# A change to a kernel

A Trainium2 kernel in raw Bass. Each change is traced through the code before it is run; then its result is given, and at the end why.

## The inputs

From the reference program:

~~~python
D_MODEL = 1024
BATCH = 1
SEQ = 256
DEPTH = 2
EPS = 1e-6
ROPE_THETA = 500000.0
Q_BLOCK = 128
D_FF = 2816
NEG_BIG = -1e30
FORCE_SCORE = 1e9
A_HEADS = 6
A_Q_RANK = 192
A_KV_RANK = 128
A_NOPE = 64
A_ROPE = 32
A_V = 64
B_HEADS = 6
B_KV_GROUPS = 2
B_HPG = B_HEADS // B_KV_GROUPS
B_DH = 64
B_ROT = B_DH // 4
CMP_LEN = 32
CMP_STRIDE = 16
SLC_LEN = 64
SLC_TOPN = 16
WINDOW = 512
C_HEADS = 4
C_DH = 32
C_ROT = C_DH // 4
MIX_WIDTH = A_HEADS * A_V + B_HEADS * B_DH + C_HEADS * 2 * C_DH
A_COLS = A_Q_RANK + A_KV_RANK + A_ROPE
B_COLS = B_HEADS * B_DH + 6 * B_KV_GROUPS * B_DH + 3 * B_HEADS
C_COLS = 3 * C_HEADS * 2 * C_DH
IN_COLS = A_COLS + B_COLS + C_COLS
DEPTH_2 = 1
D_MIX = 2 * D_MODEL
D_SSD = D_MIX // 2
D_SC = D_MIX - D_SSD
SSD_HEADDIM = 64
SSD_HEADS = D_SSD // SSD_HEADDIM
SSD_GROUPS = 4
SSD_HPG = SSD_HEADS // SSD_GROUPS
SSD_STATE = 128
SSD_CONV = 4
D_XBC = D_SSD + 2 * SSD_GROUPS * SSD_STATE
CHUNK = 128
SC_GROUPS = 16
SC_CONV = 3
N_META = 16
TOP_K = 2
def setup_inputs(seed=0):
    out = dict(first_inputs(seed))
    for name, value in second_inputs(seed + 1).items():
        if name != "x":
            out[name + "_2"] = value
    return out
def setup_inputs(seed=0):
    import zlib
    import numpy as np
    out = dict(_drawn_inputs(seed))
    spreads = {}
    factors = {'mla_q_norm': 6.252,
     'mla_kv_norm': 6.299,
     'nsa_pe_k': 5.56,
     'diff_sub_norm': 3.485,
     'ssd_conv_b_2': 2.965,
     'ssd_norm_2': 3.706,
     'sc_norm_2': 3.328,
     'norm_ffn_2': 3.145,
     'router_group_b_2': 4.363,
     'router_expert_b_2': 4.185,
     'norm_final_2': 2.833}
    for name, (base, spread) in spreads.items():
        noise = np.random.default_rng([zlib.crc32(name.encode()), seed]).standard_normal(out[name].shape)
        drawn = base * np.exp(spread * noise) if base else spread * noise
        out[name] = jnp.asarray(drawn.astype(out[name].dtype))
    for name, factor in factors.items():
        out[name] = (out[name] * factor).astype(out[name].dtype)
    return out
~~~

## The kernel

This version passes the check below. Parts that the changes do not touch are left out, as marked.

~~~python
from contextlib import ExitStack
import numpy as np
import concourse.bass as bass
from concourse import mybir
F32 = mybir.dt.float32
F32R = mybir.dt.float32r
BF16 = mybir.dt.bfloat16
I32 = mybir.dt.int32
ALU = mybir.AluOpType
ACT = mybir.ActivationFunctionType
AX = mybir.AxisListType.X
P = 128
D = 1024
KT = D // P
T = 256
META = 16
TT = T + META
FF = 2816
EPS = 1e-6
NEG = -1e30
UNIT = 2048
# ... lines 22 to 39 left out
DE = 512
# ... lines 41 to 49 left out
K_ID = _take(128)
K_ONE = _take(128)
# ... lines 52 to 58 left out
K_INV = _take(3)
# ... lines 60 to 64 left out
K_COLS = _off
def constants():
# ... lines 67 to 96 left out
class Marks:
    def __init__(self, sem, names):
        self.sem, self.names, self.next = sem, list(names), 0
    def inc(self, name):
        assert self.names[self.next % len(self.names)] == name, (name, self.names[self.next % len(self.names)])
        self.next += 1
        return 1
    def at(self, name, round_=0):
        return round_ * len(self.names) + (self.names.index(name) + 1)
def build(nc, a, out):
    ctx = ExitStack()
    with ctx:
        def sb(name, shape, dt=F32):
            return ctx.enter_context(nc.sbuf_tensor(name, shape, dt))
        def sem(name):
            return ctx.enter_context(nc.semaphore(name))
        raw = [sb(f"unit_raw{i}", [P, UNIT]) for i in range(3)]
        high = [sb(f"unit_high{i}", [P, UNIT], F32R) for i in range(3)]
        low = [sb(f"unit_low{i}", [P, UNIT], F32R) for i in range(3)]
        X = sb("X", [P, KT, TT])
        TMP = sb("TMP", [P, KT, TT])
        UH = sb("UH", [P, KT, TT], F32R)
        UL = sb("UL", [P, KT, TT], F32R)
# ... lines 120 to 124 left out
        HL = sb("HL", [P, 2, TT], F32R)
        K = sb("K", [P, K_COLS])
        GC = sb("GC", [P, 96])
        CW = sb("CW", [P, 104])
        eps = sb("eps", [P, 1])
        quarter = sb("quarter", [P, 1])
# ... lines 131 to 138 left out
        RSC = sb("RSC", [P, 2])
# ... lines 140 to 147 left out
        psum = ctx.enter_context(nc.psum_tensor("psum", [P, 8, 512], F32))
        parts = {"one": arena, "two": arena, "moe": arena}
        def own(part, name, shape, dt=F32):
# ... lines 151 to 158 left out
        ARG = own("one", "ARG", [P, 3, T])
        COS = own("one", "COS", [P, 3, T])
        SIN = own("one", "SIN", [P, 3, T])
        PROJ_AT = parts["one"]
        PROJ = own("one", "PROJ", [P, 18, T])
# ... lines 164 to 166 left out
        ROT = own("one", "ROT", [P, 10, T])
        U2H = nc.alloc_sbuf_tensor_at("U2H", [P, KT, T], F32R, offset=PROJ_AT)
        U2L = nc.alloc_sbuf_tensor_at("U2L", [P, KT, T], F32R, offset=ROT_AT)
        RTMP = own("one", "RTMP", [P, 512])
# ... lines 171 to 191 left out
        SUMS = own("one", "SUMS", [P, HEADS, 2])
# ... lines 193 to 211 left out
        XIN = PROJ[:, 0:8, :].rearrange("p k t -> p (k t)").rearrange("p (t d) -> p t d", t=2)
# ... lines 213 to 236 left out
        DTX = own("two", "DTX", [P, 8, 48])
# ... lines 238 to 275 left out
        assert parts["moe"] <= XS_AT
        OTOK = TMP[:, :, :].rearrange("p k t -> p (k t)")[:, 0:2 * D].rearrange("p (t d) -> p t d", t=2)
        unit_loaded = [sem(f"unit_loaded{i}") for i in range(3)]
        unit_high = sem("unit_high_ready")
        unit_low = sem("unit_low_ready")
        unit_used = sem("unit_used")
        consts_in = sem("consts_in")
        identity_in = sem("identity_in")
# ... lines 284 to 290 stand in the diff
        bank_done = sem("mlp_bank_done")
        squares = sem("norm_squares")
        summed = sem("norm_summed")
# ... lines 294 to 296 left out
        u_high = sem("norm_u_high")
        u_low = sem("norm_u_low")
        gate_scaled = sem("mlp_gate_scaled")
        silu = sem("mlp_silu")
        h_ready = sem("mlp_h")
# ... lines 302 to 308 stand in the diff
        raw_loaded = [sem(f"expert_raw_loaded{i}") for i in range(8)]
        out_ready = sem("out_ready")
        out_done = sem("out_done")
# ... lines 312 to 317 left out
        G_BANK, U_BANK, G_BANK_1, U_BANK_1 = 4, 5, 7, 6
        def used(g, c):
            return 3 * g + (c + 4)
        def load(sp, g, c, *pieces):
            s = c % 3
            sp.wait_ge(unit_low, 3 * g + (c + 1))
            for dst, src in pieces:
                sp.dma_start(dst, src).then_inc(unit_loaded[s], 64 // len(pieces))
        def split_high(act, g, c, w=UNIT):
            s = c % 3
            act.wait_ge(unit_loaded[s], 64 * g + 64 * (c // 3 + 1))
            act.wait_ge(unit_used, 3 * g + (c + 1))
            act.activation(high[s][:, 0:w], raw[s][:, 0:w], ACT.Copy).then_inc(unit_high, 1)
        def split_low(dve, g, c, w=UNIT):
            s = c % 3
            dve.wait_ge(unit_high, 3 * g + (c + 1))
            dve.tensor_tensor(low[s][:, 0:w], raw[s][:, 0:w], high[s][:, 0:w].bitcast(F32),
                              ALU.subtract).then_inc(unit_low, 1)
        def unit_ready(pe, g, c):
            pe.wait_ge(unit_low, 3 * g + (c + 4))
        def mm3(pe, dst, wh, wl, xh, xl, start, stop):
            pe.matmul(dst, wh, xh, start=start, stop=False, skip_group_check=True)
            pe.matmul(dst, wh, xl, start=False, stop=False, skip_group_check=True)
            return pe.matmul(dst, wl, xh, start=False, stop=stop, skip_group_check=True)
        SEQ = slice(META, TT)
        CASTS = ((id_b, K_ID), (tri_b, K_TRI), (one_b, K_ONE), (maskT_b, K_MASKT))
        U1 = UH[:, :, SEQ], UL[:, :, SEQ]
        U2 = U2H[:, :, :], U2L[:, :, :]
        def late_fold(dve, i):
            dve.wait_ge(squares, 2 * i + 2)
            dve.tensor_tensor(TMP[:, 0:4, SEQ], TMP[:, 0:4, SEQ], TMP[:, 4:8, SEQ], ALU.add)
            dve.drain()
            dve.tensor_tensor(TMP[:, 0:2, SEQ], TMP[:, 0:2, SEQ], TMP[:, 2:4, SEQ], ALU.add)
# ... lines 351 to 357 stand in the diff
            for j in range(4):
                act.wait_ge(x_ready, 4 * i + (j + 1))
                for k in (2 * j, 2 * j + 1):
                    ins = act.activation(u[0][:, k, :], X[:, k, SEQ], ACT.Copy, scale=gain(k))
                ins.then_inc(u_high, 1)
            if unit is not None:
                split_high(act, *unit)
            for half in range(2):
                k = slice(4 * half, 4 * half + 4)
                act.activation(TMP[:, k, SEQ], X[:, k, SEQ], ACT.Square).then_inc(squares, 1)
        def late_std_act(act, i):
            act.wait_ge(stat, i + 1)
            act.activation(STD[:, SEQ], psum[:, 6, SEQ], ACT.Sqrt, scale=1.0 / D, bias=eps[:, :]).then_inc(std, 1)
        def late_low(dve, i, j, gain, u=U1):
            dve.wait_ge(u_high, 4 * i + (j + 1))
            for k in (2 * j, 2 * j + 1):
                ins = dve.scalar_tensor_tensor(out=u[1][:, k, :], in0=X[:, k, SEQ], scalar=gain(k), in1=u[0][:, k, :].bitcast(F32),
                                               op0=ALU.mult, op1=ALU.subtract)
            ins.then_inc(u_low, 1)
        def late_rstd(dve, i):
            dve.wait_ge(std, i + 1)
            dve.reciprocal(RSTD[:, SEQ], STD[:, SEQ])
            dve.drain()
# ... lines 381 to 395 stand in the diff
                    up_units(wu, g + it, c0, it)
# ... lines 397 to 415 stand in the diff
                    w = slice(k * 256 + m * P, k * 256 + m * P + P)
                    mm = mm3(pe, psum[:, bank, m * T:(m + 1) * T], high[s][:, w], low[s][:, w],
                             u[0][:, k, :], u[1][:, k, :], start=(n == 0), stop=(k == KT - 1))
                mm.then_inc(unit_used, 1)
            def down(g_, c, it, first, last=False):
                s = c % 3
                hh, hl = (HH_LAST, HL_LAST) if last else (HH, HL)
                unit_ready(pe, g_, c)
                pe.wait_ge(h_low, f * STEPS + it + 1)
                for d in range(KT):
                    for m in range(2):
                        w = slice(m * D + d * P, m * D + d * P + P)
                        mm = mm3(pe, psum[:, d // 2, (d % 2) * T:(d % 2 + 1) * T], high[s][:, w], low[s][:, w],
                                 hh[:, m, 0:T], hl[:, m, 0:T], start=(first and d % 2 == 0 and m == 0), stop=True)
                    if last and d % 2 and d < KT - 1:
                        mm.then_inc(bank_done, 1)
                mm.then_inc(unit_used, 1)
            def step(g_, c, it):
                pe.wait_ge(gate_scaled, f * STEPS + it)
# ... lines 435 to 442 stand in the diff
            down(g, c0 + 4, 0, True)
            with pe.Fori(2, STEPS) as it:
# ... lines 445 to 458 stand in the diff
            silu_step(g, c0, 0)
            high_step(0)
# ... lines 461 to 472 stand in the diff
                split_high(act, g + it, c0 + 1)
                silu_step(g + it, c0 - 1, it)
                split_high(act, g + it, c0 + 2)
# ... lines 476 to 481 stand in the diff
            split_high(act, g, c0 + MLP_UNITS - 1)
            high_step(last, HH_LAST)
            split_high(act, g, c0 + MLP_UNITS)
        def mlp_dve(dve, f, i, g, c0, vectors=False):
            def gate(g_, c, bank=G_BANK):
                dve.wait_ge(unit_used, used(g_, c))
                dve.tensor_tensor(SG[:, :, 0:T], two(psum[:, bank, :]), RSTD2, ALU.mult).then_inc(gate_scaled, 1)
            def product(g_, c, it, first=False, bank=U_BANK):
# ... lines 490 to 492 left out
                dve.wait_ge(unit_used, used(g_, c))
# ... lines 494 to 512 left out
            split_low(dve, g, c0 + 6)
            low_step(1)
            if vectors:
                dve.wait_ge(start_act, 1)
                dve.tensor_tensor(GG[:, :], GC[:, 48:56], GC[:, 56:64], ALU.mult)
                dve.tensor_tensor(GFE[:, :], GC[:, 48:56], GC[:, 48:56], ALU.mult)
                dve.tensor_copy(GNEXT[:, 0:KT], GC[:, 8:16])
# ... lines 520 to 525 stand in the diff
            with dve.Fori(2, STEPS - 1) as it:
                split_low(dve, g + it, c0 + 1)
                gate(g + it, c0 - 1)
                split_low(dve, g + it, c0 + 2)
                product(g + it, c0, it)
                split_low(dve, g + it, c0 + 3)
# ... lines 532 to 539 left out
        def mlp_residual(dve, f, g, c, i=None, gain=None):
            for j in range(4):
                if j < 3:
                    dve.wait_ge(bank_done, 3 * f + (j + 1))
                else:
                    dve.wait_ge(unit_used, used(g, c))
                dve.scalar_tensor_tensor(out=X[:, 2 * j:2 * j + 2, SEQ], in0=two(psum[:, j, :]), scalar=0.5,
                                         in1=X[:, 2 * j:2 * j + 2, SEQ], op0=ALU.mult, op1=ALU.add).then_inc(x_ready, 1)
# ... lines 548 to 564 left out
        pe_marks = Marks(sem("mixer_pe"), ["stat", "uq0", "uq1", "uq2", "nope", "mla_v", "s0", "s1",
# ... lines 566 to 574 left out
        act_marks = Marks(sem("mixer_act"), ["sq", "std", "lam", "uq0", "uq1", "uq2", "nope", "mla_v", "e0", "e1", "h1e", "pt0", "pt1", "e2",
# ... lines 576 to 580 left out
        dve_marks = Marks(sem("mixer_dve"), ["p0", "p1", "cqn", "lam_in", "p2", "p3", "kpe", "rot1", "rot0", "p4", "ra", "blocks", "p5",
# ... lines 582 to 588 left out
        pool_marks = Marks(sem("mixer_pool"), ["cos0", "cos1", "qcos", "cos2", "cos3", "cos4"])
# ... lines 590 to 594 left out
        ROTS = [(slice(QB0, QB1 + 1), slice(0, 2), 1), (slice(QB2, KC + 1), slice(2, 4), 1),
# ... lines 596 to 603 left out
        OUT_WIDTH = [len(tiles) * D for tiles in OUT_TILES]
# ... lines 605 to 608 left out
        def head_of(h):
            if h < 6:
                return QA[:, h, :], KA[:, h, :], VA, h * 64, C_A
            if h < 14:
                n, s = divmod(h - 6, 2)
                rows = slice((n % 2) * 64 + s * 32, (n % 2) * 64 + s * 32 + 32)
# ... lines 615 to 617 left out
            rows = slice(gq * 64, gq * 64 + 64)
            return ROT[rows, j, :], ROT[rows, R_KS + kind, :], VB, kind * 128 + gq * 64, C_NSA
        def small_loads(sp, l, group):
# ... lines 621 to 623 left out
            with nc.allow_non_contiguous_dma(reason="small vectors"):
# ... lines 625 to 644 left out
                first, last = ((0, 3), (3, 4), (4, 5), (5, len(transfers)))[group]
                for dst, src in transfers[first:last]:
                    sp.dma_start(dst, src).then_inc(small_in, 16)
        SMALLS = 18
        def mixer_sp(sp, l, g):
            rows = bass.ds(l * D, D)
# ... lines 651 to 656 left out
            def swap(n):
                dst, (tiles, _, table) = SWAP[n], ROTS[n]
                src = PROJ[:, tiles, :]
# ... lines 660 to 664 left out
                for x1, x2 in halves_:
                    sp.dma_start(dst[x1], src[x2]).then_inc(swapped[n], 16)
                    sp.dma_start(dst[x2], src[x1]).then_inc(swapped[n], 16)
            def stacks(n, src):
                for gq in range(2):
                    r = slice(gq * 64, gq * 64 + 64)
                    sp.dma_start(STACK[0:64, n, gq, :], src[r, :]).then_inc(stacks_in[n], 16)
                    sp.dma_start(STACK[64:128, n, gq, 0:T - 1], src[r, 1:T]).then_inc(stacks_in[n], 16)
            x1, x2 = slice(64, 80), slice(80, 96)
# ... lines 674 to 680 left out
            for j, (first, second) in enumerate(((B_KC, B_KC + P), (C_Q, C_Q + P), (C_Q + 256, C_Q + 384), (C_Q + 512, C_Q + 640),
                                                 (B_KC + 256, B_KC + 512), (B_KC + 384, B_KC + 640))):
                c = C1 + 3 + j
                if j == 3:
                    sp.wait_ge(DM.sem, DM.at("p0", l))
                    sp.dma_start(KX[x1], PROJ[x2, CQ1, :]).then_inc(key_swapped, 16)
                    sp.dma_start(KX[x2], PROJ[x1, CQ1, :]).then_inc(key_swapped, 16)
                elif j == 5:
# ... lines 689 to 694 left out
                    sp.dma_start(QX[x1], QA[x2, :, :]).then_inc(query_swapped, 16)
# ... lines 696 to 703 left out
            for u, tiles in enumerate(OUT_TILES):
                c = C2 + u
                dst = raw[c % 3][:, 0:OUT_WIDTH[u]].rearrange("p (a d) -> p a d", d=D)
# ... lines 707 to 717 left out
        def mixer_pe(pe, l, g, i):
# ... lines 719 to 751 left out
            def unit(j):
                first_half(j)
                second_half(j)
            def score(h, t):
                q, k, _, _, _ = head_of(h)
# ... lines 757 to 779 left out
            def values(h):
# ... lines 781 to 783 left out
                _, _, v, c, _ = head_of(h)
# ... lines 785 to 904 left out
            for n in range(6):
                for gq in range(2):
                    rows = slice(gq * 64, gq * 64 + 64)
# ... lines 908 to 990 left out
        def mixer_act(act, l, g):
            def high_of(n):
                split_high(act, g, C1 + n, UNIT if n < PROJ_UNITS else OUT_WIDTH[n - PROJ_UNITS] if n < PROJ_UNITS + OUT_UNITS else UNIT)
            def weights(h):
                act.wait_ge(DM.sem, DM.at(f"m{h}", l))
                for t, (c0, c1) in enumerate(((0, P), (P, 3 * P))):
                    ins = act.activation(PROB[:, h % 4, c0:c1], PROB[:, h % 4, c0:c1], ACT.Exp, bias=MX[:, h % 4, t:t + 1],
                                         scale=-1.0, accum_out=SUMS[:, h, t:t + 1])
# ... lines 999 to 1002 left out
            def token_values(j, mark, col):
                act.wait_ge(unit_used, used(g, C1 + j))
                for t in range(2):
                    ins = act.activation(VB[:, t, col:col + 256], psum[:, PROJ_BANK[j], t * 256:t * 256 + 256], ACT.Copy,
                                         scale=RSC[:, t:t + 1])
# ... lines 1008 to 1052 left out
            for gq in range(2):
                rows = slice(gq * 64, gq * 64 + 64)
# ... lines 1055 to 1127 left out
        def mixer_dve(dve, l, g, i):
# ... lines 1129 to 1134 left out
            def rotated(n):
                _, tiles, table = ROTS[n]
# ... lines 1137 to 1141 left out
            def maxima(h):
# ... lines 1143 to 1145 left out
                for t, (c0, c1, m0) in enumerate(((0, P, K_MASK.start), (P, 3 * P, K_ZERO.start))):
                    ins = dve.tensor_tensor_reduce(out=PROB[:, h % 4, c0:c1], in0=psum[:, b, c0:c1], in1=K[:, m0:K_MASK.stop],
                                                   scale=-head_of(h)[4], scalar=3e38, op0=ALU.add, op1=ALU.min,
# ... lines 1149 to 1174 left out
            def evacuate(p):
# ... lines 1176 to 1186 left out
                _, n = sparse_of(2 * p)
# ... lines 1188 to 1433 left out
        L_B = {1: (4, 5, 6, 4), 2: (7, 4, 5, 7)}
# ... lines 1435 to 1718 left out
        def hybrid_act(act):
# ... lines 1720 to 1781 left out
            def decay_exp(n, gq):
                act.wait_ge(QM.sem, QM.at(f"l{n}{gq}"))
                for r in range(4):
                    h = gq * 4 + r
                    ins = act.activation(MT[:, h, :], psum[:, L_B[n][gq], r * P:(r + 1) * P], ACT.Exp,
                                         bias=DTX[:, 3, n * 16 + h:n * 16 + h + 1])
# ... lines 1788 to 2094 left out
        def hybrid_pool(pool):
# ... lines 2096 to 2104 left out
            _, dt, dA, e, s1, s2, p, neg = (DTX[:, n, :] for n in (0, 1, 2, 3, 4, 5, 6, 7))
# ... lines 2106 to 2151 left out
        GROUPS, PER_GROUP = 4, 4
# ... lines 2153 to 2168 left out
        G_B, U_B, Y_B, T_B, W_B = 0, 1, 2, 4, 7
# ... lines 2170 to 2203 left out
        def expert_load(sp, group, j, kind, u):
            e = unit_of(j, kind, u)
            s = (e + 3) % RAWS
            if kind < 2:
                w = a[("expert_w_gate_2", "expert_w_up_2")[kind]]
                row = group * (PER_GROUP * D) + (j * D + u * 512)
                dst, src = raw_x[s][:, :].rearrange("p (k f) -> p k f", k=4), w[bass.ds(row, 512), :]
            else:
                row = group * (PER_GROUP * DE) + (j * DE + u * 256)
                dst, src = raw_x[s][:, :].rearrange("p (k f) -> p k f", k=2), a["expert_w_down_2"][bass.ds(row, 256), :]
# ... lines 2214 to 2422 left out
        def expert_pe(pe):
# ... lines 2424 to 2430 left out
            def projection(bank, g, j, kind, q, first=False):
                for u in range(2):
                    if first and j == 1 and kind == 0 and u == 1:
                        slot_weights()
                    e = unit_of(j, kind, u)
                    s = e % SPLITS
                    if e < 2:
                        pe.wait_ge(ug_low, 2 * q + (u + 1))
                    pe.wait_ge(unit_low, 3 * g + (EU + e + 4))
                    for kk in range(4):
                        k = 4 * u + kk
                        w = slice(kk * 512, kk * 512 + 512)
                        pe.matmul(psum[:, bank, :], UH[:, k, 0:P], high_x[s][:, w], start=(k == 0), stop=False)
                        pe.matmul(psum[:, bank, :], UL[:, k, 0:P], high_x[s][:, w], start=False, stop=False)
                        mm = pe.matmul(psum[:, bank, :], UH[:, k, 0:P], low_x[s][:, w], start=False, stop=(k == KT - 1))
                    mm.then_inc(unit_used, 1)
# ... lines 2447 to 2451 left out
            def down(g, j, q, more):
                pe.wait_ge(h_low, (4 * q + (EB + j)) + 1)
                hh, hl = last_h(j, more)
                for u in range(2):
# ... lines 2456 to 2459 left out
                    pe.wait_ge(unit_low, 3 * g + (EU + e + 4))
                    for half in range(2):
                        dst = psum[:, Y_B + half, :]
                        for kk in range(2):
                            m = 2 * u + kk
                            first, final = j == 0 and m == 0, j == 3 and m == 3
# ... lines 2466 to 2471 left out
                    mm.then_inc(unit_used, 1)
# ... lines 2473 to 2496 left out
        def expert_act(act):
            def high_step(j, q, more):
                act.wait_ge(h_trans, 4 * q + (j + 1))
                act.activation(last_h(j, more)[0], psum[:, T_B, :].rearrange("p (m s) -> p m s", m=4), ACT.Copy).then_inc(h_high, 1)
            def silu_step(j, q, g):
                if j:
                    act.wait_ge(h_ready, 4 * q + (EB + j))
                act.wait_ge(unit_used, used(g, EU + unit_of(j, 0, 1)))
# ... lines 2505 to 2507 left out
            def one_pass(q, more, first=False):
# ... lines 2509 to 2527 left out
                act.activation(YTH[:, 0:512], psum[:, Y_B, :], ACT.Copy).then_inc(y_high, 1)
                act.wait_ge(unit_used, used(g, EU + unit_of(3, 2, 1)))
                act.activation(YTH[:, 512:D], psum[:, Y_B + 1, :], ACT.Copy).then_inc(y_high, 1)
# ... lines 2531 to 2538 left out
            for n in range(2):
# ... lines 2540 to 2542 left out
                act.activation(RS[:, 2 + n:3 + n], SS[:, n, 0:1], ACT.Sqrt, scale=1.0 / D, bias=eps[:, :]).then_inc(final_sq, 1)
        def expert_dve(dve):
# ... lines 2545 to 2549 left out
            def product(g, j, q):
                dve.wait_ge(silu, (4 * q + (EB + j)) + 1)
                dve.wait_ge(unit_used, used(g, EU + unit_of(j, 1, 1)))
# ... lines 2553 to 2555 left out
            def one_pass(q, more, first=False):
# ... lines 2557 to 2592 left out
                for half in range(2):
                    cols = slice(half * 512, half * 512 + 512)
                    dve.wait_ge(y_high, 2 * q + (half + 1))
                    dve.tensor_tensor(YTL[:, cols], psum[:, Y_B + half, :], YTH[:, cols].bitcast(F32), ALU.subtract).then_inc(y_low, 1)
# ... lines 2597 to 2618 left out
        POS_I = nc.alloc_sbuf_tensor_at("POS_I", [P, T], I32, offset=parts["one"])
        TWO_PI = 6.283185307179586
        PI_1 = 6.28125
        PI_2 = float(np.float32(round((TWO_PI - PI_1) * 2 ** 20) / 2 ** 20))
        PI_3 = TWO_PI - PI_1 - PI_2
        ROUND = 12582912.0
# ... lines 2625 to 2635 stand in the diff
            sp.dma_start(METAN[0:META, :], a["meta_tokens_2"]).then_inc(small2_in, 16)
            sp.dma_start(WDT[:, :, :], a["w_in_2"][:, DT0:DT0 + 16].rearrange("(k p) f -> p k f", p=P)).then_inc(small2_in, 16)
            for n, name in enumerate(("dt_bias_2", "A_log_2", "D_skip_2")):
                sp.dma_start(ROWS2[:, n, :], a[name].to_broadcast([P, 16])).then_inc(small2_in, 16)
            sp.dma_start(WR[:, :, 0:4], a["router_group_w_2"].rearrange("(k p) f -> p k f", p=P)).then_inc(small2_in, 16)
# ... lines 2641 to 2719 stand in the diff
        def _(sp):
# ... lines 2721 to 2727 stand in the diff
            hybrid_sp(sp)
            expert_sp(sp)
# ... lines 2730 to 2735 left out
        @block.tensor
        def _(pe):
# ... lines 2738 to 2744 stand in the diff
            router_pe(pe)
            expert_pe(pe)
# ... lines 2747 to 2756 stand in the diff
                late_std_act(act, 3 * l + 1)
                mixer_act(act, l, g)
                split_high(act, g, C3 + 1)
                late_norm_act(act, 3 * l + 2, layer_gain(32, l), U2)
                mlp_act(act, 2 * l + 1, 3 * l + 2, g, C3)
                late_norm_act(act, 3 * l + 3, next_gain(l), unit=(g, LAYER_UNITS + 1))
            hybrid_act(act)
            router_act(act)
            expert_act(act)
# ... lines 2766 to 2775 stand in the diff
                mlp_residual(dve, 2 * l, g, C1 - 1, 3 * l + 1, layer_gain(16, l))
                split_low(dve, g, C1 + 1)
                late_fold(dve, 3 * l + 1)
                split_low(dve, g, C1 + 2)
# ... lines 2780 to 2783 left out
                split_low(dve, g, LAYER_UNITS + 1)
            hybrid_dve(dve)
            router_dve(dve)
# ... lines 2787 to 2792 stand in the diff
            hybrid_pool(pool)
STACKED = {"ffn1_wg": 0, "ffn1_wu": 0, "ffn1_wd": 0, "ffn2_wg": 0, "ffn2_wu": 0, "ffn2_wd": 0, "w_in": 0, "w_out": 0,
           "mla_w_uq": 0, "mla_w_ukv": 0, "nsa_phi_k1": 0, "nsa_phi_v1": 0, "nsa_phi_k2": 0, "nsa_phi_v2": 0,
           "w_in_2": 0, "w_out_2": 0, "router_group_w_2": 0, "router_expert_w_2": 0, "x": 0}
TILED = ("ffn1_norm", "mix_norm", "ffn2_norm", "norm_mix_2", "norm_ffn_2", "ssd_norm_2",
# ... lines 2798 to 2833 left out
~~~

## The check

Each version is built for the chip and then run in the instruction-level simulator with its race detector on. The run must end, and the outputs must be finite and agree with the reference within bounds. A version can fail by a data race, a semaphore race, a deadlock, NaN or inf, wrong values, a read of memory that it has not written, or a refusal by the build. The simulator fills memory that was never written with NaN and refuses most reads of bytes that still belong to an earlier tile.

## Change 1, to the kernel above

~~~diff
--- before.py
+++ after.py
@@ -284,7 +284,6 @@
         angles_in = sem("angles_in")
         tables = sem("rotation_tables")
         vectors_in = sem("vectors_in")
-        inputs_in = sem("inputs_in")
         small_in = sem("small_weights_in")
         small2_in = sem("small_weights_2_in")
         x_ready = sem("x_ready")
@@ -302,7 +301,17 @@
         h_high = sem("mlp_h_high")
         h_low = sem("mlp_h_low")
         start_pe, start_act, start_dve = (sem(f"start_{e}") for e in ("pe", "act", "dve"))
-        SM = Marks(start_dve, ["zeros", "angles"])
+        SM = Marks(start_dve, ["unread", "zeros"])
+        TM = Marks(start_pe, ["x0", "gain", "x1", "x2", "x3", "vectors"])
+        angles = sem("rotation_angles")
+        ones_in = sem("ones_in")
+        gain_in = sem("first_gain_in")
+        slice_in = [sem(f"input_slice_in_{j}") for j in range(4)]
+        gate_in = [sem(f"first_gate_in_{j}") for j in range(4)]
+        up_in = [sem(f"first_up_in_{h}") for h in range(2)]
+        first_gain = sem("first_gain_ready")
+        first_high = sem("first_pieces_high")
+        first_low = sem("first_pieces_low")
         residual = sem("hybrid_residual")
         ssd_over = sem("hybrid_scan_over")
         gains_in = sem("gain_rows_in")
@@ -351,7 +360,7 @@
             dve.drain()
             dve.tensor_tensor(TMP[:, 0, SEQ], TMP[:, 0, SEQ], TMP[:, 1, SEQ], ALU.add).then_inc(summed, 1)
         def late_norm_pe(pe, i):
-            pe.wait_ge(consts_in, 32)
+            pe.wait_ge(ones_in, 16)
             pe.wait_ge(summed, i + 1)
             pe.matmul(psum[:, 6, SEQ], K[:, K_ONE], TMP[:, 0, SEQ], start=True, stop=True).then_inc(stat, 1)
         def late_norm_act(act, i, gain, u=U1, unit=None):
@@ -381,15 +390,16 @@
         def two(ap):
             return ap.rearrange("p (m t) -> p m t", m=2)
         RSTD2 = RSTD[:, SEQ].unsqueeze(1).to_broadcast([P, 2, T])
-        def mlp_sp(sp, l, g, c0, wg, wu, wd, small=False):
+        def mlp_sp(sp, l, g, c0, wg, wu, wd, small=False, opened=False):
             def up_units(w, g_, c, it):
                 load(sp, g_, c, (raw[c % 3][:, :].rearrange("p (k f) -> p k f", k=KT),
                                  w[bass.ds(l * D, D), bass.ds(it * 256, 256)].rearrange("(k p) f -> p k f", p=P)))
             def down_unit(g_, c, it):
                 load(sp, g_, c, (raw[c % 3][:, :].rearrange("p (a d) -> p a d", a=2),
                                  wd[bass.ds(l * FF + it * 256, 256), :].rearrange("(a p) d -> p a d", p=P)))
-            up_units(wg, g, c0, 0)
-            up_units(wu, g, c0 + 1, 0)
+            if not opened:
+                up_units(wg, g, c0, 0)
+                up_units(wu, g, c0 + 1, 0)
             def steps(a_, b_):
                 with sp.Fori(a_, b_) as it:
                     up_units(wg, g + it, c0 - 1, it)
@@ -397,19 +407,29 @@
                     down_unit(g + it, c0 + 1, it - 1)
             if small:
                 for n in range(4):
-                    steps(1 + 2 * n, 3 + 2 * n)
+                    if opened and n == 0:
+                        up_units(wg, g + 1, c0 - 1, 1)
+                        vectors_sp(sp)
+                        up_units(wu, g + 1, c0, 1)
+                        down_unit(g + 1, c0 + 1, 0)
+                        constants_sp(sp)
+                        steps(2, 3)
+                    else:
+                        steps(1 + 2 * n, 3 + 2 * n)
                     small_loads(sp, l, n)
                 steps(9, STEPS)
             else:
                 steps(1, STEPS)
             down_unit(g, c0 + MLP_UNITS - 1, STEPS - 1)
-        def mlp_pe(pe, f, i, g, c0, u=U1):
+        def mlp_pe(pe, f, i, g, c0, u=U1, opened=False):
             def projection(bank, g_, c, first, norm=False):
                 s = c % 3
                 unit_ready(pe, g_, c)
                 for n in range(2 * KT):
                     k, m = (n // 2, n % 2) if first else (n % KT, n // KT)
                     if norm and n == KT:
+                        if opened:
+                            pe.wait_ge(start_act, 1)
                         late_norm_pe(pe, i)
                     if first and n % 4 == 0:
                         pe.wait_ge(u_low, 4 * i + (k // 2 + 1))
@@ -435,8 +455,9 @@
                 projection(G_BANK, g_, c, False)
                 pe.wait_ge(h_ready, f * STEPS + it)
                 projection(U_BANK, g_, c + 1, False)
-            projection(G_BANK, g, c0, True)
-            projection(U_BANK, g, c0 + 1, False)
+            if not opened:
+                projection(G_BANK, g, c0, True)
+                projection(U_BANK, g, c0 + 1, False)
             projection(G_BANK_1, g, c0 + 2, False, norm=True)
             pe.wait_ge(std, i + 1)
             projection(U_BANK_1, g, c0 + 3, False)
@@ -445,14 +466,22 @@
                 step(g + it, c0 - 1, it)
                 down(g + it, c0 + 1, it - 1, False)
             down(g, c0 + MLP_UNITS - 1, STEPS - 1, False, last=True)
-        def mlp_act(act, f, i, g, c0, trig=False):
+        def mlp_act(act, f, i, g, c0, trig=False, opened=False):
             def silu_step(g_, c, it):
                 act.wait_ge(gate_scaled, f * STEPS + it + 1)
                 act.activation(SG[:, :, 0:T], SG[:, :, 0:T], ACT.Silu).then_inc(silu, 1)
             def high_step(it, dst=HH):
                 act.wait_ge(h_ready, f * STEPS + it + 1)
                 act.activation(dst[:, :, 0:T], H[:, :, 0:T], ACT.Copy).then_inc(h_high, 1)
+            def rotation_tables():
+                act.wait_ge(angles, 1)
+                act.activation(COS[:, :, :], ARG[:, :, :], ACT.Abs)
+                act.activation(SIN[:, :, :], ARG[:, :, :], ACT.Sin)
+                act.drain()
+                act.activation(COS[:, :, :], COS[:, :, :], ACT.Sin, scale=-1.0, bias=quarter[:, :]).then_inc(tables, 1)
             split_high(act, g, c0 + 2)
+            if opened:
+                vectors_act(act)
             split_high(act, g, c0 + 3)
             split_high(act, g, c0 + 4)
             late_std_act(act, i)
@@ -461,12 +490,8 @@
             silu_step(g, c0 + 2, 1)
             split_high(act, g, c0 + 5)
             split_high(act, g, c0 + 6)
-            if trig:
-                act.wait_ge(start_dve, SM.at("angles"))
-                act.activation(COS[:, :, :], ARG[:, :, :], ACT.Abs)
-                act.activation(SIN[:, :, :], ARG[:, :, :], ACT.Sin)
-                act.drain()
-                act.activation(COS[:, :, :], COS[:, :, :], ACT.Sin, scale=-1.0, bias=quarter[:, :]).then_inc(tables, 1)
+            if trig and not opened:
+                rotation_tables()
             act.wait_ge(unit_used, used(g, c0 + 4))
             high_step(1)
             with act.Fori(2, STEPS - 1) as it:
@@ -476,6 +501,8 @@
                 split_high(act, g + it, c0 + 3)
                 act.wait_ge(unit_used, used(g + it, c0 + 1))
                 high_step(it)
+            if trig and opened:
+                rotation_tables()
             last = STEPS - 1
             split_high(act, g, c0 + 3 * last + 1)
             silu_step(g, c0 + 3 * last - 1, last)
@@ -520,6 +547,7 @@
                 dve.tensor_tensor(GNEXT[:, KT:2 * KT], GC[:, 48:56], GC[:, 56:64], ALU.mult)
                 dve.drain()
                 dve.tensor_scalar(GFE[:, :], GFE[:, :], EPS, None, ALU.add)
+                dve.wait_ge(ones_in, 16)
                 dve.wait_ge(consts_in, 32)
                 for dst, src in CASTS:
                     dve.tensor_copy(dst[:, :], K[:, src])
@@ -2625,11 +2653,35 @@
         GAINS = [("ffn1_norm", 16), ("mix_norm", 16), ("ffn2_norm", 16), ("final_norm", 8), ("norm_mix_2", 8),
                  ("norm_ffn_2", 8), ("ssd_norm_2", 8), ("sc_norm_2", 8)]
         TAPS = [("ssd_conv_w_2", 64), ("ssd_conv_b_2", 16), ("sc_conv_w_2", 24)]
+        def gate_piece(j):
+            return raw[0][:, 512 * j:512 * j + 512], a["ffn1_wg"][256 * j:256 * j + 256, 0:256].rearrange("(k p) f -> p k f", p=P)
+        def up_half(h):
+            return raw[1][:, 1024 * h:1024 * h + 1024], a["ffn1_wu"][512 * h:512 * h + 512, 0:256].rearrange("(k p) f -> p k f", p=P)
         def start_sp(sp):
+            sp.nop().then_inc(unit_loaded[0], 64)
+            sp.nop().then_inc(unit_loaded[1], 64)
+            x = a["x"].rearrange("(t p) d -> p t d", p=P)
+            for j in range(4):
+                f = slice(256 * j, 256 * j + 256)
+                sp.dma_start(XIN[:, :, f], x[:, :, f]).then_inc(slice_in[j], 16)
+                if j == 0:
+                    sp.dma_start(PROJ[0:16, 12, 0:P], a["ffn1_norm"]).then_inc(gain_in, 16)
+            for h in range(2):
+                dst, src = up_half(h)
+                sp.dma_start(dst.rearrange("p (k f) -> p k f", k=4), src).then_inc(up_in[h], 16)
+        def vectors_sp(sp):
+            sp.dma_start(K[:, K_ONE], a["constants"][:, K_ONE]).then_inc(ones_in, 16)
+            for tile, rows in ((12, GAINS), (13, TAPS)):
+                row = 0
+                for name, n in rows:
+                    if name != "ffn1_norm":
+                        sp.dma_start(PROJ[row:row + n, tile, 0:P], a[name]).then_inc(vectors_in, 16)
+                    row += n
             sp.dma_start(K[:, K_INV], a["constants"][:, K_INV]).then_inc(angles_in, 16)
             sp.dma_start(POS_I[:, :], a["positions"].to_broadcast([P, T])).then_inc(angles_in, 16)
-            sp.dma_start(K[:, K_ID], a["constants"][:, K_ID]).then_inc(identity_in, 16)
-            sp.dma_start(XIN, a["x"].rearrange("(t p) d -> p t d", p=P)).then_inc(inputs_in, 16)
+        def constants_sp(sp):
+            for part in (slice(K_ONE.stop, K_INV.start), slice(K_INV.stop, K_COLS)):
+                sp.dma_start(K[:, part], a["constants"][:, part]).then_inc(consts_in, 16)
         SMALLS2 = 9
         def start_small_sp(sp):
             sp.wait_ge(mixer_free, LAYERS + 1)
@@ -2641,79 +2693,154 @@
             sp.dma_start(WR[:, :, 4:20], a["router_expert_w_2"].rearrange("(k p) f -> p k f", p=P)).then_inc(small2_in, 16)
             sp.dma_start(RB20[:, 0:4], a["router_group_b_2"].to_broadcast([P, 4])).then_inc(small2_in, 16)
             sp.dma_start(RB20[:, 4:20], a["router_expert_b_2"].to_broadcast([P, 16])).then_inc(small2_in, 16)
+        def turned_input(k):
+            return psum[:, k // 2, (k % 2) * T:(k % 2) * T + T]
         def start_pe_program(pe):
             pe.nop().then_inc(unit_used, 3)
+            pe.wait_ge(start_dve, SM.at("unread"))
+            for _ in range(14):
+                pe.matmul(psum[:, 7, 0:T], HL[:, 0, 0:P], HL[:, 0, 0:T], start=True, stop=True, skip_group_check=True)
+            def turn(j):
+                pe.wait_ge(slice_in[j], 16)
+                for k in (2 * j, 2 * j + 1):
+                    for t in range(2):
+                        mm = pe.transpose(turned_input(k)[:, t * P:t * P + P], XIN[:, t, k * P:k * P + P], K[:, K_ID])
+                mm.then_inc(start_pe, TM.inc(f"x{j}"))
+            def gate_part(j):
+                parts = [(k, m, slice(k * 256 + m * P, k * 256 + m * P + P), psum[:, G_BANK, m * T:(m + 1) * T])
+                         for k in (2 * j, 2 * j + 1) for m in range(2)]
+                pe.wait_ge(u_high, j + 1)
+                if j < 3:
+                    pe.wait_ge(first_high, j + 1)
+                else:
+                    pe.wait_ge(unit_high, 1)
+                for k, m, w, dst in parts:
+                    pe.matmul(dst, high[0][:, w], UH[:, k, SEQ], start=(k == 0 and m == 0), stop=False, skip_group_check=True)
+                pe.wait_ge(u_low, j + 1)
+                for k, m, w, dst in parts:
+                    pe.matmul(dst, high[0][:, w], UL[:, k, SEQ], start=False, stop=False, skip_group_check=True)
+                if j < 3:
+                    pe.wait_ge(first_low, j + 1)
+                else:
+                    unit_ready(pe, 0, 0)
+                for k, m, w, dst in parts:
+                    mm = pe.matmul(dst, low[0][:, w], UH[:, k, SEQ], start=False, stop=(k == KT - 1), skip_group_check=True)
+                return mm
             pe.wait_ge(identity_in, 16)
-            pe.wait_ge(inputs_in, 16)
-            for k in range(KT):
-                for t in range(2):
-                    mm = pe.transpose(psum[:, 1 + k // 2, (k % 2) * T + t * P:(k % 2) * T + t * P + P], XIN[:, t, k * P:k * P + P], K[:, K_ID])
-                if k % 4 == 3:
-                    mm.then_inc(start_pe, 1)
-            pe.wait_ge(vectors_in, 16 * (len(GAINS) + len(TAPS)))
-            pe.transpose(psum[:, 0, 0:88], PROJ[0:88, 12, 0:P], K[0:88, 0:88])
-            pe.transpose(psum[:, 0, P:P + 104], PROJ[0:104, 13, 0:P], K[0:104, 0:104]).then_inc(start_pe, 1)
-            for n in range(4):
-                pe.matmul(psum[:, 7, :], K[:, K_ID], XIN[:, 0, 0:512], start=True, stop=True, skip_group_check=True)
+            turn(0)
+            pe.wait_ge(gain_in, 16)
+            pe.transpose(psum[:, 6, 0:16], PROJ[0:16, 12, 0:P], K[0:16, 0:16]).then_inc(start_pe, TM.inc("gain"))
+            turn(1)
+            gate_part(0)
+            turn(2)
+            gate_part(1)
+            turn(3)
+            gate_part(2)
+            gate_part(3).then_inc(unit_used, 1)
+            for h in range(2):
+                if h == 0:
+                    pe.wait_ge(first_low, 4)
+                else:
+                    unit_ready(pe, 0, 1)
+                for m in range(2):
+                    for k in range(4 * h, 4 * h + 4):
+                        w = slice(k * 256 + m * P, k * 256 + m * P + P)
+                        mm = mm3(pe, psum[:, U_BANK, m * T:(m + 1) * T], high[1][:, w], low[1][:, w], UH[:, k, SEQ], UL[:, k, SEQ],
+                                 start=(h == 0 and m == 0 and k == 0), stop=(k == KT - 1))
+            mm.then_inc(unit_used, 1)
+            pe.wait_ge(vectors_in, 16 * (len(GAINS) + len(TAPS) - 1))
+            pe.transpose(psum[:, 6, 0:88], PROJ[0:88, 12, 0:P], K[0:88, 0:88])
+            pe.transpose(psum[:, 6, P:P + 104], PROJ[0:104, 13, 0:P], K[0:104, 0:104]).then_inc(start_pe, TM.inc("vectors"))
         def start_act_program(act):
-            row = 0
-            for name, n in GAINS:
-                act.dma_start(PROJ[row:row + n, 12, 0:P], a[name]).then_inc(vectors_in, 16)
-                row += n
-            row = 0
-            for name, n in TAPS:
-                act.dma_start(PROJ[row:row + n, 13, 0:P], a[name]).then_inc(vectors_in, 16)
-                row += n
+            act.dma_start(K[:, K_ID], a["constants"][:, K_ID]).then_inc(identity_in, 16)
+            for j in range(4):
+                dst, src = gate_piece(j)
+                act.dma_start(dst.rearrange("p (k f) -> p k f", k=2), src).then_inc(gate_in[j], 16)
             act.wait_ge(start_dve, SM.at("zeros"))
             act.activation(STD[:, 0:1], eps[:, :], ACT.Copy, scale=eps[:, :])
-            act.wait_ge(start_pe, 1)
+            act.wait_ge(start_pe, TM.at("gain"))
+            act.activation(GC[:, 0:16], psum[:, 6, 0:16], ACT.Copy).then_inc(first_gain, 1)
+            act.drain()
+            for j in range(4):
+                act.wait_ge(start_pe, TM.at(f"x{j}"))
+                for k in (2 * j, 2 * j + 1):
+                    ins = act.activation(UH[:, k, SEQ], turned_input(k), ACT.Copy, scale=GC[:, k:k + 1])
+                ins.then_inc(u_high, 1)
+                act.wait_ge(gate_in[j], 16)
+                w = slice(512 * j, 512 * j + 512)
+                act.activation(high[0][:, w], raw[0][:, w], ACT.Copy).then_inc(first_high if j < 3 else unit_high, 1)
             for j in range(2):
-                act.activation(X[:, 2 * j:2 * j + 2, SEQ], two(psum[:, 1 + j, :]), ACT.Copy).then_inc(x_ready, 1)
-            split_high(act, 0, 0)
-            for part in (slice(K_ID.stop, K_INV.start), slice(K_INV.stop, K_COLS)):
-                act.dma_start(K[:, part], a["constants"][:, part]).then_inc(consts_in, 16)
-            act.wait_ge(start_pe, 3)
-            act.activation(GC[:, 0:88], psum[:, 0, 0:88], ACT.Copy)
-            act.activation(CW[:, :], psum[:, 0, P:P + 104], ACT.Copy).then_inc(start_act, 1)
+                act.activation(X[:, 2 * j:2 * j + 2, SEQ], two(psum[:, j, :]), ACT.Copy).then_inc(x_ready, 1)
+            for h in range(2):
+                act.wait_ge(up_in[h], 16)
+                w = slice(1024 * h, 1024 * h + 1024)
+                act.activation(high[1][:, w], raw[1][:, w], ACT.Copy).then_inc(first_high if h == 0 else unit_high, 1)
+                j = 2 + h
+                act.activation(X[:, 2 * j:2 * j + 2, SEQ], two(psum[:, j, :]), ACT.Copy).then_inc(x_ready, 1)
+            for half in range(2):
+                k = slice(4 * half, 4 * half + 4)
+                act.activation(TMP[:, k, SEQ], psum[:, 2 * half:2 * half + 2, :].rearrange("p b (k t) -> p (b k) t", k=2), ACT.Square)\
+                   .then_inc(squares, 1)
+        def vectors_act(act):
+            act.wait_ge(start_pe, TM.at("vectors"))
+            act.activation(GC[:, 16:88], psum[:, 6, 16:88], ACT.Copy)
+            act.activation(CW[:, :], psum[:, 6, P:P + 104], ACT.Copy).then_inc(start_act, 1)
             act.drain()
         def start_dve_program(dve):
+            dve.memset(HL[:, 0, 0:T].bitcast(F32), 0.0).then_inc(start_dve, SM.inc("unread"))
             dve.nop().then_inc(unit_low, 3)
             dve.nop().then_inc(mixer_free, 1)
-            dve.memset(eps[:, :], EPS)
+            dve.memset(eps[:, :], EPS).then_inc(start_dve, SM.inc("zeros"))
             dve.memset(eps2[:, :], EPS * EPS)
             dve.memset(KCMP[:, :], 0.0)
             dve.memset(VBLK[:, :, :], 0.0)
-            dve.memset(quarter[:, :], TWO_PI / 4).then_inc(start_dve, SM.inc("zeros"))
-            dve.wait_ge(angles_in, 32)
-            dve.tensor_copy(RTMP[:, 0:T], POS_I[:, :])
-            dve.drain()
+            dve.memset(quarter[:, :], TWO_PI / 4)
+            dve.wait_ge(first_gain, 1)
+            for j in range(4):
+                dve.wait_ge(u_high, j + 1)
+                for k in (2 * j, 2 * j + 1):
+                    ins = dve.scalar_tensor_tensor(out=UL[:, k, SEQ], in0=turned_input(k), scalar=GC[:, k:k + 1],
+                                                   in1=UH[:, k, SEQ].bitcast(F32), op0=ALU.mult, op1=ALU.subtract)
+                ins.then_inc(u_low, 1)
+                if j < 3:
+                    dve.wait_ge(first_high, j + 1)
+                else:
+                    dve.wait_ge(unit_high, 1)
+                w = slice(512 * j, 512 * j + 512)
+                dve.tensor_tensor(low[0][:, w], raw[0][:, w], high[0][:, w].bitcast(F32), ALU.subtract)\
+                   .then_inc(first_low if j < 3 else unit_low, 1)
+            for h in range(2):
+                if h == 0:
+                    dve.wait_ge(first_high, 4)
+                else:
+                    dve.wait_ge(unit_high, 2)
+                w = slice(1024 * h, 1024 * h + 1024)
+                dve.tensor_tensor(low[1][:, w], raw[1][:, w], high[1][:, w].bitcast(F32), ALU.subtract)\
+                   .then_inc(first_low if h == 0 else unit_low, 1)
+        def start_pool_program(pool):
+            ang, turns = ROT[:, 0:3, :], ROT[:, 3:6, :]
+            pool.wait_ge(angles_in, 32)
+            pool.tensor_copy(RTMP[:, 0:T], POS_I[:, :])
+            pool.drain()
             for n in range(3):
-                dve.tensor_scalar(ROT[:, n, :], RTMP[:, 0:T], K[:, K_INV.start + n:K_INV.start + n + 1], None, ALU.mult)
-            dve.drain()
-            ang, turns = ROT[:, 0:3, :], ROT[:, 3:6, :]
-            dve.tensor_scalar(turns, ang, 1.0 / TWO_PI, None, ALU.mult)
-            dve.drain()
-            dve.tensor_scalar(turns, turns, ROUND, None, ALU.add)
-            dve.drain()
-            dve.tensor_scalar(turns, turns, ROUND, None, ALU.subtract)
-            dve.drain()
+                pool.tensor_scalar(ROT[:, n, :], RTMP[:, 0:T], K[:, K_INV.start + n:K_INV.start + n + 1], None, ALU.mult)
+            pool.drain()
+            pool.tensor_scalar(turns, ang, 1.0 / TWO_PI, None, ALU.mult)
+            pool.drain()
+            pool.tensor_scalar(turns, turns, ROUND, None, ALU.add)
+            pool.drain()
+            pool.tensor_scalar(turns, turns, ROUND, None, ALU.subtract)
+            pool.drain()
             for part in (PI_1, PI_2, PI_3):
-                dve.scalar_tensor_tensor(out=ARG[:, :, :].rearrange("p n t -> p (n t)"), in0=turns.rearrange("p n t -> p (n t)"),
-                                         scalar=-part, in1=(ang if part == PI_1 else ARG[:, :, :]).rearrange("p n t -> p (n t)"),
-                                         op0=ALU.mult, op1=ALU.add)
-                dve.drain()
-            dve.tensor_scalar(ARG[:, :, :], ARG[:, :, :], 3.1415925, -3.1415925, ALU.min, ALU.max)\
-               .then_inc(start_dve, SM.inc("angles"))
-            dve.wait_ge(start_pe, 2)
-            dve.wait_ge(x_ready, 2)
-            for j in range(2, 4):
-                dve.tensor_copy(X[:, 2 * j:2 * j + 2, SEQ], two(psum[:, 1 + j, :])).then_inc(x_ready, 1)
+                pool.tensor_scalar(ROT[:, 6:9, :], turns, -part, None, ALU.mult)
+                pool.drain()
+                pool.tensor_tensor(ARG[:, :, :], ROT[:, 6:9, :], ang if part == PI_1 else ARG[:, :, :], ALU.add)
+                pool.drain()
+            pool.tensor_scalar(ARG[:, :, :], ARG[:, :, :], 3.1415925, -3.1415925, ALU.min, ALU.max).then_inc(angles, 1)
         def next_gain(l):
             return lambda k: GNEXT[:, bass.ds(l * KT + k, 1)]
         def layer_gain(first, l):
             return lambda k: GC[:, bass.ds(first + l * 8 + k, 1)]
-        def gain(first):
-            return lambda k: GC[:, first + k:first + k + 1]
         LG = LAYER_UNITS // 3
         block = ctx.enter_context(nc.Block())
         @block.sync
@@ -2721,7 +2848,7 @@
             start_sp(sp)
             for l in range(LAYERS):
                 g = l * LG
-                mlp_sp(sp, l, g, 0, a["ffn1_wg"], a["ffn1_wu"], a["ffn1_wd"], small=True)
+                mlp_sp(sp, l, g, 0, a["ffn1_wg"], a["ffn1_wu"], a["ffn1_wd"], small=True, opened=(l == 0))
                 mixer_sp(sp, l, g)
                 mlp_sp(sp, l, g, C3, a["ffn2_wg"], a["ffn2_wu"], a["ffn2_wd"])
             start_small_sp(sp)
@@ -2738,7 +2865,7 @@
             start_pe_program(pe)
             for l in range(LAYERS):
                 g = l * LG
-                mlp_pe(pe, 2 * l, 3 * l, g, 0)
+                mlp_pe(pe, 2 * l, 3 * l, g, 0, opened=(l == 0))
                 mixer_pe(pe, l, g, 3 * l + 1)
                 mlp_pe(pe, 2 * l + 1, 3 * l + 2, g, C3, U2)
             hybrid_pe(pe)
@@ -2747,10 +2874,9 @@
         @block.scalar
         def _(act):
             start_act_program(act)
-            late_norm_act(act, 0, gain(0), unit=(0, 1))
             for l in range(LAYERS):
                 g = l * LG
-                mlp_act(act, 2 * l, 3 * l, g, 0, trig=True)
+                mlp_act(act, 2 * l, 3 * l, g, 0, trig=True, opened=(l == 0))
                 split_high(act, g, C1 + 1)
                 late_norm_act(act, 3 * l + 1, layer_gain(16, l))
                 split_high(act, g, C1 + 2)
@@ -2766,10 +2892,6 @@
         @block.vector
         def _(dve):
             start_dve_program(dve)
-            split_low(dve, 0, 0)
-            for j in range(4):
-                late_low(dve, 0, j, gain(0))
-            split_low(dve, 0, 1)
             for l in range(LAYERS):
                 g = l * LG
                 mlp_dve(dve, 2 * l, 3 * l, g, 0, vectors=True)
@@ -2787,6 +2909,7 @@
             expert_dve(dve)
         @block.gpsimd
         def _(pool):
+            start_pool_program(pool)
             pool.wait_ge(consts_in, 32)
             for l in range(LAYERS):
                 mixer_pool(pool, l)
~~~

### Trace

1. Hunks in order.
   - Semaphores: `inputs_in` goes. `SM` becomes unread=1, zeros=2. New `TM` on `start_pe` runs x0=1, gain=2, x1=3, x2=4, x3=5, vectors=6. New `angles`, `ones_in`, `gain_in`, `slice_in`, `gate_in`, `up_in`, `first_gain`, `first_high`, `first_low`.
   - `late_norm_pe` waits `ones_in` instead of `consts_in`.
   - `mlp_sp`: with `opened`, skips units 0 and 1 and unrolls trip 1 around `vectors_sp` and `constants_sp`.
   - `mlp_pe`: with `opened`, skips the first two projections and adds a `start_act` wait before the bank 6 statistic.
   - `mlp_act`: `vectors_act` after unit 2; rotation tables after the loop.
   - `mlp_dve`: an added `ones_in` wait.
   - Start programs: x in four slices, gate in four pieces, up in two halves; banks 0-3 hold x transposed, 4 gate, 5 up, 6 gain rows and vectors, 7 warm-up. The angles move to the Pool engine (`ROT`, `RTMP`, `ARG`).
   - Main blocks: the layer 0 opening calls are removed; `opened=(l == 0)`.

2. Unit counters. Is each count what the later formulas expect?
   - `unit_loaded[0]` and `[1]` get 64 from SP nops. `split_high(act, 1, 0)` on slot 0 waits 64+64=128: nop plus one load. Slot 2, unit 2, waits 64 from its own load. No wait for 64 remains on slots 0 or 1, so the nop cannot release a reader early.
   - `unit_high`: piece j=3 gives 1, up half 1 gives 2, unit 2 gives 3, which `split_low(dve, 0, 2)` waits for.
   - `unit_low`: 3 from the nop, then 4 and 5. `unit_ready(pe, 0, 0)` wants 4 and `unit_ready(pe, 0, 1)` wants 5.
   - `unit_used`: 3, then 4 after `gate_part(3)`, 5 after up. `split_high` of units 3 and 4 waits 4 and 5.
   - The Trainium skill says a DMA semaphore must be 0 at first DMA use. Here it is 64. Every remaining wait on it is a full total, so no value is ambiguous; whether the builder objects is not shown. A small risk stays.

3. SP loads for `opened`. `up_units(wg, 1, -1, 1)`: slot 2, waits `unit_low` 3, met by the nop. `up_units(wu, 1, 0, 1)`: slot 0, waits 4. `down_unit(1, 1, 0)`: slot 1, waits 5. `unit_low` 4 follows all four DVE reads of `raw[0]`, each of which waited for the ACT copy of that piece, so overwriting `raw[0]` is ordered. `steps(2, 3)` is one trip, it=2, then `small_loads(0)`; trips 3 onwards follow as before.

4. Deadlock around the vectors? ACT runs `split_high` of unit 2, then waits vectors=6. PE reaches that after up, needing `vectors_in` 160 = 16·(8+3-1). `vectors_sp` issues 7+3=10 DMAs on `vectors_in`, after a load that waits only for 3. PE then runs half of unit 2 and waits `start_act` 1, given by `vectors_act`. ACT needs nothing from unit 2's matmuls before that. No cycle.

5. First gate group. Bank 4: `start=(k == 0 and m == 0)` clears the whole bank's bits; m=1's first write finds them clear and overwrites. Later parts (k=2..7) add, and the three passes high·UH, high·UL, low·UH match `mm3`. Piece j covers columns 512j and k=2j, 2j+1, matching `k * 256 + m * P`. Up on bank 5 starts once at h=0, m=0, k=0; the half's columns 1024h hold k=4h..4h+3. Waits: j<3 on `first_high`/`first_low` j+1, the last on `unit_high` 1 and unit 0 ready. For h=0, `first_low` 4 follows DVE's wait on `first_high` 4. The values are right.

6. Bank 6. Gain rows go to columns 0:16; ACT copies them and drains before using `GC` as scale; DVE waits `first_gain`. The vectors transposes overwrite columns 0:88 after PE has waited `u_high`, which follows ACT's gain read. They read `PROJ[0:88, 12]`: rows 0-15 from `gain_in`, already waited, rows 16-87 from `vectors_in`. The statistic writes columns 16:272 of bank 6; the new `start_act` wait places it after both ACT copies. Ordered.

7. Banks 0-3. PE writes bank j, ACT reads after x{j}, and DVE reads after `u_high` j+1. ACT later reads banks 0-3 again for `X` and the squares. Does anything order ACT's second read of bank 0 after DVE's read? ACT has no wait on `u_low`, so no semaphore orders it. Both are reads, so no data can change. The Trainium skill's PSUM page, however, counts reads against reads of one bank and quadrant as a collision when simultaneous. By its cost formulas ACT spends about 0.7 µs on two 256-column copies and 0.6 µs on a 512 split per slice. DVE spends about 0.8 µs and 0.6 µs, a small lag. When ACT starts on bank 0, DVE is about at bank 3; ACT reaches bank 3 only after two X copies, two 1024-column splits and a third X copy. Simultaneous access is unlikely on the expected schedule, but this stays the weakest place.

8. Reuse of banks 0-3 by `down(g, c0 + 4, 0, True)`. PE waits `h_low`, from DVE. The product needs the normalisation, whose `late_fold` waits `squares` 2; those two ACT squares come after all X copies. DVE's own bank reads precede in its queue. Closed.

9. `X` and `x_ready`. ACT alone gives 1 to 4. DVE's residual gives 5 onward, long after its dependency on `squares` 2. So no two engines race on the count, and DVE reads `X` after ACT wrote it.

10. Constants. K_ID, K_ONE, K_INV and the two parts in `constants_sp` cover K from K_ID onward. PE no longer waits `consts_in`; DVE does in the `vectors` branch, before its `Fori(2, STEPS - 1)`, and PE waits DVE's `gate_scaled` before the mixer. K_ID for `CASTS`: PE waited `identity_in`, and DVE follows through `first_gain`. Closed.

11. `quarter` is now written after "zeros". ACT reads it in `rotation_tables`, after the loop, by which time it has waited for `gate_scaled` from DVE, later in DVE's queue. `eps` carries the "zeros" increment itself. Closed.

12. Pool angles. All operands are SBUF, elementwise, same partitions, with drains between dependent steps. `-part*turns` then add replaces the fused form; `ROT[:, 6:9]` is inside the 10 tiles. ACT waits `angles` before touching `ARG`; DVE's later mixer writes to `ROT` follow the last `h_high`, which ACT issues after that wait. Layer 1 finds `angles` still at 1 and `ARG` in place. `POS_I` sits past part "one"; what else uses those bytes is in left-out lines.

13. Warm-up. `HL[:, 0, 0:T]` is zeroed through a float32 bitcast and PE waits "unread" before 14 matmuls into bank 7. The bytes are written before the read; bank 7's next user starts its own group on PE. Whether the builder wants a float32r producer, the Trainium skill does not say.

14. Removed names: `gain(first)`, `inputs_in` and the "angles" mark have no remaining use in the printed lines.

15. Weighing. Counts, groups and reuse all close. The riskiest new access is ACT's second read of banks 0-3 beside DVE's reads; they are reads only, and the reuse is closed by `dve.wait_ge(squares, 2 * i + 2)`. Smaller doubts are the nop increment on a DMA semaphore and the bitcast memset. The forecast is that the version passes.

Verdict before the run: it passes the check (chance of passing: 72 in 100).

### Result

The version failed with a data race.

~~~text
PsumBankConflict: PSUM bank conflict (core 0): Activation READ(psum) and the earlier DVE READ(psum) both use PSUM bank 2, partitions 0-31, and nothing orders them: the earlier instruction is DVE instruction #14 and engine Activation is only synchronized with DVE instructions through #12.
Prior Instruction I-10224 : DVE TensorScalarPtr out=[dt.float32r@UL_set+1376:[[2176, 128], [1, 256]]] in=[dt.float32@psum_set+1280:[[4096, 128], [1, 256]], dt.float32@GC_set+5:[[96, 128], [1, 1]], dt.float32@UH_set+1376:[[2176, 128], [1, 256]]] op0=AluOpType.mult reverse0=False op1=AluOpType.subtract reverse1=False apply_transpose=False is_tensor_scalar_addr=False is_scalar_tensor_tensor=True is_tensor_tensor_scan=False negate_second_output=False  update:S[norm_u_low]++1
Current Instruction I-8492 : ACT Activation out=[dt.float32@X_set+1104:[[2176, 128], [272, 2], [1, 256]]] in=[dt.float32@psum_set+1024:[[4096, 128], [1, 512]], 0, 1, 0] func=ActivationFunctionType.Copy  update:S[x_ready]++1
Prior Instruction Traceback:
  File
~~~

## Trying a fix

Step 7 found this pair and dismissed it: Activation's X copy of PSUM bank 2 against DVE instruction #14, the k=5 `UL` read. Activation knows DVE only through #12, via x3 and `gate_part(1)`; banks 2 and 3 need `u_low` 3 and 4 before their copies, which also orders the squares.

~~~diff
--- before.py
+++ after.py
@@ -2777,4 +2777,5 @@
                 act.activation(high[1][:, w], raw[1][:, w], ACT.Copy).then_inc(first_high if h == 0 else unit_high, 1)
                 j = 2 + h
+                act.wait_ge(u_low, j + 1)
                 act.activation(X[:, 2 * j:2 * j + 2, SEQ], two(psum[:, j, :]), ACT.Copy).then_inc(x_ready, 1)
             for half in range(2):
~~~

Counts 3 and 4 of `u_low` follow DVE's last reads of banks 2 and 3; banks 0 and 1 are ordered already through x3. DVE reaches count 4 needing only `u_high` 4 and `first_high` 3, both given earlier in the Activation queue, so no cycle forms. Later `u_low` increments come from the same engine in order. A second fault hidden behind this one, perhaps in left-out lines, is the remaining risk. Chance of passing: 82 in 100.

The patched version passed the check.

The run confirms that the two waits order the copies of banks 2 and 3; it was not run on a chip. The patch cures the fault: each of the two copies, and what Activation issues behind it, now waits for DVE's last read of its bank. One wait for `u_low` 4 before the first `X` copy would also serve, with more order. "needing only `u_high` 4 and `first_high` 3" omits `first_gain` 1, also given earlier by Activation.

## Why change 1 failed

The deciding rule is the one in the message and in the Trainium skill's page on PSUM: two engines may not be in one bank and quadrant together, reads included. If they overlap, a chip raises `PSUM_COLLISION`, and colliding reads can return wrong data. Before the change ACT copied banks 1 and 2 and DVE copied banks 3 and 4, while `late_low` read `X` in SBUF, so ACT and DVE shared no bank of the transposed input.

The trace in hindsight. Step 7 quoted the collision rule for reads, then closed on "Simultaneous access is unlikely on the expected schedule", an estimate of durations standing in for a wait. The race detector asks for an order, not for a likely gap. Its reason "Both are reads, so no data can change" is false as well: the bank keeps its contents, but colliding reads can return wrong values. Its estimate also followed ACT to bank 3 and passed over bank 2, which ACT reaches one split and one copy earlier.

Step 7 was also wrong that nothing orders bank 0. PE waits for `u_low` in `gate_part(0)` and `gate_part(1)`, both before `turn(3)` and ACT's wait for x3, and so carries the order for banks 0 and 1. Following that chain one slice further shows that `gate_part(2)` and `gate_part(3)` come after `turn(3)`, so banks 2 and 3 are left out.

Step 15 repeated "they are reads only". The wait it cited, `dve.wait_ge(squares, 2 * i + 2)`, helps to close PE's later reuse of the banks, but it makes DVE wait for ACT and cannot hold ACT behind DVE's reads. The patched version adds a wait in that missing direction.

To carry over. When a change makes two engines access the same quadrant of a PSUM bank, treat the accesses as conflicting, two reads included, and trace, bank by bank, the semaphore chain that orders them, including order inherited through a third engine; an estimate of timing does not close it.
